# A two-layer transformer trunk with gated feed-forward, mixing and embedding-gate blocks

A Trainium2 kernel in Tile, and a series of changes to it. Each change is traced through the code, then its result is given.

The residual `h` stays in SBUF as eight feature blocks of 512 tokens, and each of the two layers runs `ffn`, `mix`, `ffn` and `ple` on it. Nearly all products with weights are made from three matmuls on high and low parts, by `mm3` or written out in place, and most of the gate and up blocks in `ffn` are formed from sums of weight quarters and token halves. A `Stage` holds gain-scaled but unnormalised copies of `h`; the per-token factor `st.rb` is computed beside the matmuls by `tok` and `bc` and applied to their results. PSUM tiles carry the tags `ps` and `pm`, and many weights stream through the `wraw`, `whi` and `wlo` slots. Data dependencies order the engines; `ffn` keeps the order of the code on every engine, while `mix` and `ple` keep it on the PE only.

## The inputs

The reference program's inputs, by name, type and shape:

~~~text
x: float32 [1, 512, 1024]
p: float32 [2, 1, 512, 256]
positions: int32 [1, 512]
ffn1_norm: float32 [2, 1024]
ffn1_w_gate: float32 [2, 1024, 2816]
ffn1_w_up: float32 [2, 1024, 2816]
ffn1_w_down: float32 [2, 2816, 1024]
mix_norm: float32 [2, 1024]
w_in: float32 [2, 1024, 1744]
mla_q_norm: float32 [2, 384]
mla_w_uq: float32 [2, 384, 768]
mla_kv_norm: float32 [2, 256]
mla_w_ukv: float32 [2, 256, 1024]
mlstm_conv_w: float32 [2, 5, 256]
mlstm_conv_b: float32 [2, 256]
mlstm_w_q: float32 [2, 4, 64, 64]
mlstm_w_k: float32 [2, 4, 64, 64]
mlstm_i_bias: float32 [2, 2, 4]
mlstm_f_bias: float32 [2, 2, 4]
mlstm_head_norm: float32 [2, 256]
mlstm_skip: float32 [2, 256]
fnet_w: float32 [2, 4, 64, 64]
fnet_b: float32 [2, 256]
w_out: float32 [2, 1024, 1024]
ffn2_norm: float32 [2, 1024]
ffn2_w_gate: float32 [2, 1024, 2816]
ffn2_w_up: float32 [2, 1024, 2816]
ffn2_w_down: float32 [2, 2816, 1024]
ple_gate_norm: float32 [2, 1024]
ple_w_gate: float32 [2, 1024, 1024]
ple_w_proj: float32 [2, 256, 1024]
ple_post_norm: float32 [2, 1024]
final_norm: float32 [1024]
~~~

## The kernel

This version passes the check below. Parts that the changes do not touch are left out, as marked.

~~~python
import math
from contextlib import ExitStack
import numpy as np
import concourse.bass as bass
import concourse.tile as tile
from concourse import mybir
from concourse._compat import with_exitstack
F32 = mybir.dt.float32
F32R = mybir.dt.float32r
I32 = mybir.dt.int32
AF = mybir.ActivationFunctionType
ALU = mybir.AluOpType
AX = mybir.AxisListType
P = 128
L = 2
D = 1024
T = 512
NT = T // P
NK = D // P
DFF = 2816
NF = DFF // P
QL = 384
KVL = 256
NH = 4
PLE = 256
EPS = 1e-6
HALF = T // 2
LEAD = 5
H = T // 2
PLAIN = 3
PLAIN0 = 4
GROUPS = (5, 4, 4, 4, 5)
NA = max(GROUPS) + 1
QD = 6
NB = HALF + 2
CHUNK = 8 * P
MLA_SCALE = (128 + 64) ** -0.5
_G = {}
# ... lines 39 to 43 left out
GW = _off
NG = L * GW + 8
C_ID = 0
C_ID2 = C_ID + P
C_DFT = C_ID2 + 64
C_INV = C_DFT + 2 * P
C_SGN = C_INV + 1
C_N = C_SGN + 1
TWO_PI = 2.0 * math.pi
# ... lines 53 to 55 left out
CH = {}
_n = 0
def _chunks(name, count):
    global _n
    CH[name] = _n
    _n += count
# ... lines 62 to 75 left out
NCH = _n
@with_exitstack
def trunk(ctx: ExitStack, tc, xT, pT, pos, W, gains, cst, dftc, out):
    nc = tc.nc
    pools = lambda name, bufs, **kw: ctx.enter_context(tc.tile_pool(name=name, bufs=bufs, **kw))
# ... lines 81 to 86 left out
    def bank(tag="ps"):
        return ps.tile([P, T], F32, tag=tag, name=tag)
    mm = nc.tensor.matmul
    V, S, G = nc.vector, nc.scalar, nc.gpsimd
    gv = cp.tile([P, NG], F32, name="gv")
    nc.gpsimd.dma_start(gv, gains)
    cs = cp.tile([P, C_N], F32, name="cs")
    ident = cs[:, C_ID:C_ID + P]
    ones = cp.tile([P, 1], F32, name="ones")
    V.memset(ones, 1.0)
    ident2 = cp.tile([P, 64], F32R, name="ident2")
    def late_constants():
        S.copy(ident2, cs[:, C_ID2:C_ID2 + 64])
    def gcol(l, name, i=0):
        o, _ = _G[name]
        c = l * GW + o + i
        return gv[:, c:c + 1]
    def lo_of(lo, x, hi):
        V.tensor_tensor(lo, x, hi.bitcast(F32), op=ALU.subtract)
    def split(hi, lo, x):
        S.copy(hi, x)
        lo_of(lo, x, hi)
    ahead = {}
    def stream(l, c, width=CHUNK):
        if (l, c) in ahead:
            return ahead.pop((l, c))
        raw = wp.tile([P, width], F32, tag="wraw", name="wraw", bufs=2)
        nc.sync.dma_start(raw, W[l, c, :, 0:width])
        hi = wp.tile([P, width], F32R, tag="whi", name="whi")
        lo = wp.tile([P, width], F32R, tag="wlo", name="wlo")
        split(hi, lo, raw)
        return hi, lo
    def stream_pieces(l, c, n):
        raw = wp.tile([P, CHUNK], F32, tag="wraw", name="wraw", bufs=2)
        hi = wp.tile([P, CHUNK], F32R, tag="whi", name="whi")
        lo = wp.tile([P, CHUNK], F32R, tag="wlo", name="wlo")
        for i in range(n):
# ... lines 124 to 126 left out
            yield hi, lo
    def mm3(o, wh, wl, xh, xl, first, last):
        mm(o, wh, xh, start=first, stop=False)
        mm(o, wh, xl, start=False, stop=False)
        mm(o, wl, xh, start=False, stop=last)
    def rsqrt(y, v, n):
        s = sp.tile([P, n], I32, tag="rs_i", name="rs_i")
        V.tensor_single_scalar(s, v.bitcast(I32), 1, op=ALU.arith_shift_right)
        g = sp.tile([P, n], I32, tag="rs_g", name="rs_g")
        V.tensor_scalar(g, s, -1.0, 1597463007.0, op0=ALU.mult, op1=ALU.add)
        g = g.bitcast(F32)
        for i in range(3):
            a = sp.tile([P, n], F32, tag="rs_a", name="rs_a")
            V.scalar_tensor_tensor(a, g, -0.5, g, op0=ALU.mult, op1=ALU.mult)
            V.tensor_tensor(a, a, v, op=ALU.mult)
            t = y if i == 2 else sp.tile([P, n], F32, tag="rs_y", name="rs_y")
            V.scalar_tensor_tensor(t, a, 1.5, g, op0=ALU.add, op1=ALU.mult)
            g = t
    class Norm:
        def __init__(self, n):
            self.n, self.acc, self.sqs = n, None, []
        def square(self, x):
            if self.acc is None:
                self.acc = sp.tile([P, T], F32, tag="sqacc", name="sqacc")
                S.activation(self.acc, x, AF.Square)
                self.sqs.append(None)
            else:
                sq = sp.tile([P, T], F32, tag="sq", name="sq", bufs=1)
                S.activation(sq, x, AF.Square)
                self.sqs.append(sq)
        def sum(self):
            sq = self.sqs.pop(0)
            if sq is not None:
                V.tensor_tensor(self.acc, self.acc, sq, op=ALU.add)
        def add(self, x):
            self.square(x)
            self.sum()
        def tok(self, by=None, pt=None):
            pt = bank("pm") if pt is None else pt
            for c in range(NT):
                mm(pt[:, c:c + 1], self.acc[:, c * P:(c + 1) * P], ones, start=True, stop=True)
            var = sp.tile([P, NT], F32, tag="var", name="var")
            r = sp.tile([P, NT], F32, tag="rtok", name="rtok", bufs=4)
            if by is None:
                V.tensor_scalar(var, pt[:, 0:NT], 1.0 / self.n, EPS, op0=ALU.mult, op1=ALU.add)
            else:
                V.scalar_tensor_tensor(var, pt[:, 0:NT], 1.0 / self.n, by, op0=ALU.mult, op1=ALU.mult)
                V.tensor_tensor(var, var, by, op=ALU.mult)
                V.tensor_scalar(var, var, EPS, None, op0=ALU.add)
            rsqrt(r, var, NT)
            if by is not None:
                V.tensor_tensor(r, r, by, op=ALU.mult)
            return r
        def bc(self, r, scale=1.0, pb=None):
            pb = bank("pm") if pb is None else pb
            for c in range(NT):
                nc.tensor.transpose(pb[:, c * P:(c + 1) * P], r[:, c:c + 1].to_broadcast([P, P]), ident)
            rb = sp.tile([P, T], F32, tag="rbc", name="rbc", bufs=3)
            S.activation(rb, pb, AF.Copy, scale=scale)
            return rb
    cosT = cp.tile([P, T], F32, name="cosT")
    sinT = cp.tile([P, T], F32, name="sinT")
    def rope_tables():
        def tile(tag, dt=F32, bufs=None):
            return sp.tile([P, T], dt, tag=tag, name="rope", bufs=bufs)
# ... lines 192 to 219 left out
    h = hp.tile([P, NK, T], F32, name="h")
    class Stage:
        def __init__(self, g):
            self.g, self.norm = g, Norm(D)
            self.hi, self.lo = [None] * NK, [None] * NK
        def chunk(self, m, norm=True):
            self.high(m, norm)
            self.low(m, norm)
        def high(self, m, norm=True):
            xh = xp.tile([P, T], F32R, tag="xh", name="xh", bufs=NK)
            S.activation(xh, h[:, m], AF.Copy, scale=self.g(m))
            self.hi[m] = xh
            if norm:
                self.norm.square(h[:, m])
        def low(self, m, norm=True):
            xl = xp.tile([P, T], F32R, tag="xl", name="xl", bufs=NK)
            V.scalar_tensor_tensor(xl, h[:, m], self.g(m), self.hi[m].bitcast(F32), op0=ALU.mult, op1=ALU.subtract)
            self.lo[m] = xl
            if norm:
                self.norm.sum()
        def tok(self):
            self.rt = self.norm.tok()
        def bc(self):
            self.rb = self.norm.bc(self.rt)
    def blocks(o, hi, lo, st, base=0, ks=range(NK)):
        for k in ks:
            b = slice((base + k) * P, (base + k + 1) * P)
            mm3(o, hi[:, b], lo[:, b], st.hi[k], st.lo[k], k == 0, k == NK - 1)
    def ffn(l, cgu, cd, st, nxt, first=False, late=False):
        with tc.tile_pool(name="ap", bufs=1) as ap, tc.manual_schedule():
            items, clock = [], [0.0]
            def item(us, run, tasks=()):
                items.append((clock[0], run, tasks))
                clock[0] += us
            def tile(tag, bufs, shape, dt=F32):
                return ap.tile([P] + shape, dt, tag=tag, name=tag, bufs=bufs)
            def qd(name="qd", dt=F32):
                return tile("qd", QD, [T], dt)
            def qa():
                return tile("qa", 4, [T])
            def pw():
                return tile("pw", 6, [2, T], F32R)
            LAST = NF - GROUPS[-1]
            acts = {}
            def act(f):
                if f not in acts:
                    acts[f] = tile("ah", NA, [T], F32R), tile("al", NA, [T], F32R)
                return acts[f]
            class Chunk:
                def __init__(self, c):
                    self.c, self.raw, self.hi, self.lo = c, None, None, None
                    if (l, c) in ahead:
                        self.hi, self.lo = ahead.pop((l, c))
                def load(self):
                    if self.raw is None and self.hi is None:
                        self.raw = wp.tile([P, CHUNK], F32, tag="wraw", name="wraw", bufs=2)
                        nc.sync.dma_start(self.raw, W[l, self.c])
                def high(self, n=1):
                    if self.hi is None:
                        self.load()
                        self.hi = wp.tile([P, CHUNK], F32R, tag="whi", name="whi")
                        for i in range(n):
                            b = slice(i * CHUNK // n, (i + 1) * CHUNK // n)
                            S.copy(self.hi[:, b], self.raw[:, b])
                def low(self):
                    if self.lo is None:
                        self.high()
                        self.lo = wp.tile([P, CHUNK], F32R, tag="wlo", name="wlo")
                        lo_of(self.lo, self.raw, self.hi)
                def tasks(self, n=1, lead=12.0):
                    def prep():
                        self.high(n)
                        self.low()
                    return [(lead + 6.0, self.load), (lead, prep)]
            np0 = PLAIN0 if first else PLAIN
            Th, Tl = [], []
            xgs, ts, side = {}, {}, []
            def step():
                for x in list(side):
                    if next(x, None) is None:
                        side.remove(x)
# ... lines 301 to 319 left out
            def combined(i):
                xg, t = xgs.pop(i), ts[i]
                V.scalar_tensor_tensor(t[:, 2], t[:, 0], -1.0, xg[:, 1, H:T], op0=ALU.mult, op1=ALU.subtract)
                V.scalar_tensor_tensor(t[:, 3], t[:, 2], -1.0, xg[:, 1, 0:H], op0=ALU.mult, op1=ALU.subtract)
            def combined_high(i):
                Th.append(tile("th", 4, [4, H], F32R))
                S.copy(Th[i], ts[i])
            def combined_low(i):
                Tl.append(tile("tl", 4, [4, H], F32R))
                lo_of(Tl[i], ts.pop(i), Th[i])
            def gate(f):
                side.append(gated(f))
                next(side[-1])
            pairs = []
            chunks = [Chunk(cgu + n) for n in range(2 * np0)]
            norm_bank = []
            def tok():
                norm_bank.append(bank("pm"))
                st.rt = st.norm.tok(pt=norm_bank[0])
            def bc():
                st.rb = st.norm.bc(st.rt, pb=norm_bank[0])
            def plain(n, ks=range(NK)):
                if n % 2 == 0 and 0 in ks:
                    pairs.append((bank("ps"), bank("pm")))
                blocks(pairs[n // 2][n % 2], chunks[n].hi, chunks[n].lo, st, ks=ks)
            def beside(n):
                if n + 2 < 2 * np0:
                    chunks[n + 2].high()
                if n + 1 < 2 * np0:
                    chunks[n + 1].low()
            def opening(n):
                def run():
# ... lines 352 to 366 left out
                    if n == 4:
                        bc()
                return run
            def opening2():
# ... lines 371 to 380 left out
                for i in range(2):
                    combined_low(i)
                tok()
                chunks[3].high()
            def later(n):
                def run():
# ... lines 387 to 389 left out
                        quarters(2)
                        quarters(3)
                    if n in (2, 3):
                        combined(n)
                        combined_high(n)
                    step()
                    if late and n == 5:
                        step()
                    for f in (range(n - 3, n - 2), {4: (0, 1), 5: (2,)}.get(n, ()))[late]:
                        if f >= 0:
                            gate(f)
                    if n in (2, 3):
                        combined_low(n)
                    if n == 2 + late:
                        bc()
                return run
            loads = lambda n: [(18.0, chunks[n].load)]
            if first:
                for n in range(2 * np0):
                    item(5.6, opening(n), loads(n))
            else:
                def prepare():
                    for n in range(2):
                        chunks[n].high()
                        chunks[n].low()
# ... lines 415 to 417 left out
            U = {}
            def parts(u, src):
                p = U[u]["w", src] = pw()
                S.copy(p[:, 0], U[u][src])
                lo_of(p[:, 1], U[u][src], p[:, 0])
            def load(u, name, half, add=None):
                up = W[l, cgu + 2 * u + 1]
                gate = W[l, cgu + 2 * u]
                def dma():
                    U[u][name] = qd()
                    nc.sync.dma_start(U[u][name], up[:, half * T:(half + 1) * T])
                def acc():
                    nc.gpsimd.dma_start(U[u][name], up[:, T:2 * T] if add == "A22" else gate[:, 0:T],
                                        accum_op=ALU.add)
                return [(24.0, dma), (17.0, acc)] if add else [(17.0, dma)]
# ... lines 433 to 439 left out
            def right(name):
                if name in ("B11", "B21", "B22"):
                    k0, c = {"B11": (0, 0), "B21": (4, 0), "B22": (4, H)}[name]
                    return [(st.hi[k0 + i][:, c:c + H], st.lo[k0 + i][:, c:c + H]) for i in range(4)]
                j = ("T1", "T3", "T2", "T4").index(name)
                return [(Th[i][:, j], Tl[i][:, j]) for i in range(4)]
            def product(u, o, wh, wl, name, first):
                for i, (bh, bl) in enumerate(right(name)):
                    b = slice(i * P, (i + 1) * P)
                    for j, (x, y) in enumerate(((wh, bh), (wh, bl), (wl, bh))):
                        mm(U[u][o], x[:, b], y, start=first and i + j == 0, stop=i == 3 and j == 2,
                           skip_group_check=not first)
            def small(tag):
                return tile(tag, 2, [H])
            h1, h2 = slice(0, H), slice(H, T)
            def finish(u):
                d = U[u]
                S.activation(d["g2"], d["g2"], AF.Silu)
                G.tensor_tensor(d["g2"], d["g2"], d["c22"], op=ALU.mult)
            def finish2(u):
                d = U.pop(u)
                ah, al = act(u)
                split(ah[:, h2], al[:, h2], d["g2"])
# ... lines 463 to 474 left out
                def run():
                    d = U[u]
                    d["E"] = bank("ps")[:, 0:H]
                    p = d["w", "S1"]
                    product(u, "E", p[:, 0], p[:, 1], "T1", True)
                    step()
                def prep():
                    parts(u, "S1")
                    sums(u)
                return run, load(u, "S1", 0, "A22") + [(7.0, prep)]
            def p2(u, after=None):
                def run():
                    d = U[u]
                    d["A"] = bank("pm")[:, 0:H]
                    hi, lo = d["gate"].hi, d["gate"].lo
                    product(u, "A", hi[:, T:2 * T], lo[:, T:2 * T], "B21", True)
                    V.tensor_tensor(d["g1"], d["g1"], d["A"], op=ALU.add)
                    G.tensor_tensor(d["g1"], d["g1"], st.rb[:, h1], op=ALU.mult)
                    step()
                    if after is not None:
                        finish2(after)
                return run, []
            def p6(u):
                def run():
                    d = U[u]
                    p = d["w", "S2"]
                    product(u, "B", p[:, 0], p[:, 1], "T2", False)
                    d["g2"] = small("g2")
                    S.copy(d["g2"], d["B"])
                return run, [(7.0, lambda: parts(u, "S2"))]
            def p7(u, after=None):
                def run():
                    d = U[u]
                    p = d["w", "S3"]
                    product(u, "B", p[:, 0], p[:, 1], "T3", False)
                    d["c22"] = small("c22")
                    S.copy(d["c22"], d["B"])
                    V.scalar_tensor_tensor(d["c22"], d["E"], -1.0, d["c22"], op0=ALU.mult, op1=ALU.subtract)
                    S.activation(d["g1"], d["g1"], AF.Silu)
                    if u >= LAST:
                        G.tensor_tensor(d["g1"], d["g1"], st.rb[:, h1], op=ALU.mult)
                        G.tensor_tensor(d["c22"], d["c22"], st.rb[:, h2], op=ALU.mult)
                    if after is not None:
                        finish(after)
                return run, load(u, "S3", 0, "A11") + [(7.0, lambda: parts(u, "S3"))]
            def p4(u):
                def run():
                    d = U[u]
                    p = d["w", "A22"]
                    product(u, "B", p[:, 0], p[:, 1], "T4", False)
                    V.scalar_tensor_tensor(d["g1"], d["B"], -1.0, d["g1"], op0=ALU.mult, op1=ALU.mult)
                    ah, al = act(u)
                    split(ah[:, h1], al[:, h1], d["g1"])
                return run, load(u, "A22", 1) + [(7.0, lambda: parts(u, "A22"))]
            def p3(u):
                def run():
                    d = U[u]
                    p = d["w", "S4"]
                    product(u, "E", p[:, 0], p[:, 1], "B22", False)
                    V.tensor_tensor(d["g2"], d["g2"], d["E"], op=ALU.add)
                    G.tensor_tensor(d["g2"], d["g2"], st.rb[:, h2], op=ALU.mult)
                return run, [(7.0, lambda: parts(u, "S4"))]
            pys = {}
            def flush(m, last):
                y = pys.pop(m)
                if not last:
                    py, y = y, qa()
                    V.tensor_tensor(y, py, st.rb, op=ALU.mult)
                V.scalar_tensor_tensor(h[:, m], y, 0.5, h[:, m], op0=ALU.mult, op1=ALU.add)
                if last:
                    nxt.high(m)
                    if m:
                        nxt.low(m - 1)
                    if m == NK - 1:
                        nxt.low(m)
            def down(f0, nf, pieces, last):
                ws = {}
                for m, a, b in pieces:
                    tasks, new = [], []
                    for j in range((m * nf + a) // 8, (m * nf + b - 1) // 8 + 1):
                        if j not in ws:
                            ws[j] = Chunk(cd + f0 + j)
                            tasks += ws[j].tasks(lead=8.0)
                    def run(m=m, a=a, b=b):
                        if a == 0:
                            pys[m] = bank("pm" if m % 2 or last and m < 4 else "ps")
                        for i in range(a, b):
                            w = ws[(m * nf + i) // 8]
                            c = slice((m * nf + i) % 8 * P, ((m * nf + i) % 8 + 1) * P)
                            mm3(pys[m], w.hi[:, c], w.lo[:, c], *acts[f0 + i], i == 0, i == nf - 1)
                        if b == nf:
                            flush(m, last)
                    yield 0.7 * (b - a), run, tasks
            def put(us, rt):
                item(us, *rt)
            SL = 1.434
# ... lines 571 to 613 left out
    def mix(l, st, nxt):
        with tc.tile_pool(name="mp", bufs=1) as mp, tc.manual_schedule(engines={mybir.EngineType.PE}):
            SLOTS = {"t2": 5, "tm": 3, "w1": 6, "sx": 4, "cx": 4, "m": 8, "hs": 2, "lat": 10}
            def t2(name, tag="t2", dt=F32):
                return mp.tile([P, T], dt, tag=tag, name=name, bufs=SLOTS[tag])
            def pair(name, tag):
                return t2(name + "h", tag, F32R), t2(name + "l", tag, F32R)
            def xpair():
                return (xp.tile([P, T], F32R, tag="xh", name="xh", bufs=NK),
                        xp.tile([P, T], F32R, tag="xl", name="xl", bufs=NK))
            def inT(i, tag="ps"):
                wh, wl = stream(l, CH["inT"] + i)
                pt = bank(tag)
                blocks(pt, wh, wl, st)
                return pt
            ys = [None] * NK
            def tokens(first, n, width, after=()):
                per = -(-NK // n)
                pns = [bank() for _ in range(NT)]
                for k in range(NK):
                    if k % per == 0:
                        wh, wl = stream(l, first + k // per, width * min(per, NK - k))
                    b = slice((k % per) * width, (k % per + 1) * width)
                    for c in range(NT):
                        ts = slice(c * P, (c + 1) * P)
                        xh, xl, pn = st.hi[k][:, ts], st.lo[k][:, ts], pns[c][:, 0:width]
                        mm(pn, xh, wh[:, b], start=k == 0, stop=False)
                        mm(pn, xh, wl[:, b], start=False, stop=False)
                        mm(pn, xl, wh[:, b], start=False, stop=k == NK - 1)
                    if k in after:
                        after[k]()
                return pns
            va = mp.tile([P, NT, NH, 65], F32, name="va")
            V.memset(va[:, :, :, 64:65], 1.0)
            g16 = mp.tile([P, NT, 16], F32, name="g16")
            o = l * GW + _G["ifb"][0]
            pns = tokens(CH["inN"], 3, 272)
            st.tok()
            pmx = [inT(0, "pm")]
            st.bc()
            pmx.append(inT(1, "pm"))
            for c in range(NT):
                V.scalar_tensor_tensor(g16[:, c], pns[c][:, 256:272], st.rt[:, c:c + 1], gv[:, o:o + 16],
                                       op0=ALU.mult, op1=ALU.add)
                S.activation(va[:, c, :, 0:64], pns[c][:, 0:256].rearrange("p (h d) -> p h d", d=64), AF.Copy,
                             scale=st.rt[:, c:c + 1])
            f8 = g16[:, :, 8:16]
            na = mp.tile([P, NT, 8], F32, name="na")
            V.scalar_tensor_tensor(na, f8, -1.0, f8, op0=ALU.mult, op1=ALU.min)
            S.activation(na, na, AF.Exp)
            S.activation(na, na, AF.Ln, bias=1.0)
            gp = mp.tile([P, NT, 2, 2, 32], F32, name="gp")
            V.memset(gp, 0.0)
            V.tensor_copy(gp[:, :, 0, :, 0:4], g16[:, :, 0:8].rearrange("p c (d h) -> p c d h", d=2))
            for d in range(2):
                V.scalar_tensor_tensor(gp[:, :, 1, d, 0:4], f8[:, :, 4 * d:4 * d + 4], 0.0, na[:, :, 4 * d:4 * d + 4],
                                       op0=ALU.min, op1=ALU.subtract)
            def row(name):
                return t2(name, "w1")[0:64]
            zrow = row("zrow")[:, 0:P]
            V.memset(zrow, 0.0)
            pq = bank("pm")
            for c in range(NT):
                nc.tensor.transpose(pq[:, c * P:(c + 1) * P], gp[:, c].rearrange("p q d h -> p (q d h)"), ident)
            iT, lfT = row("iT"), row("lfT")
            S.copy(iT, pq[0:64])
            S.copy(lfT, pq[64:128])
            mT, bT = row("mT"), row("bT")
            for d in range(2):
# ... lines 683 to 688 left out
            mprev = mp.tile([64, NT], F32, name="mprev")
# ... lines 690 to 694 left out
            blm = mp.tile([64, NT], F32, name="blm")
            V.tensor_tensor(blm[0:32], b3[0:32, :, P - 1], m3[0:32, :, P - 1], op=ALU.subtract)
            V.tensor_tensor(blm[32:64], b3[32:64, :, 0], m3[32:64, :, 0], op=ALU.subtract)
            dec = mp.tile([64, NT], F32, name="dec")
            V.tensor_tensor(dec, blm, mprev, op=ALU.add)
            S.activation(dec, dec, AF.Exp)
            rhl = mp.tile([P, T], F32R, name="rhl")
            qa, qb = t2("qa"), t2("qb")
            V.tensor_tensor(iT, iT, bT, op=ALU.subtract)
            V.tensor_tensor(bT, bT, mT, op=ALU.subtract)
            S.copy(rhl[0:64], bT)
            lo_of(rhl[64:128], bT, rhl[0:64])
            V.tensor_scalar(qb[0:64], mT, -1.0, None, op0=ALU.mult)
            for q, z, w in ((qa, iT, blm), (qb[64:128], bT, mprev)):
                V.tensor_tensor(q[0:64].rearrange("p (c t) -> p c t", t=P), z.rearrange("p (c t) -> p c t", t=P),
                                w.unsqueeze(2).to_broadcast([64, NT, P]), op=ALU.add)
            def latent_in(pt, nm, fs, tag):
                f = t2("lat", tag)
                S.copy(f, pt)
                nm.add(pt)
                fs.append(f)
            def latent_out(fs, rb, gname):
                out = []
                for j, f in enumerate(fs):
                    V.scalar_tensor_tensor(f, f, gcol(l, gname, j), rb, op0=ALU.mult, op1=ALU.mult)
                    out.append(pair("lat", "lat"))
                    split(*out[j], f)
                return out
            def halves_swapped(src):
                rot = t2("rot")
                for q in range(4):
                    nc.scalar.dma_start(rot[32 * q:32 * q + 32], src[32 * (q ^ 1):32 * (q ^ 1) + 32])
                return rot
            def rope(src, rot):
                V.tensor_tensor(src, src, cosT, op=ALU.mult)
                V.tensor_tensor(rot, rot, sinT, op=ALU.mult)
                V.tensor_tensor(src, src, rot, op=ALU.add)
            nk, fk, nq, fq = Norm(KVL), [], Norm(QL), []
            for i in (4, 5):
                latent_in(inT(i), nk, fk, "t2")
            pkr = inT(6)
            cols = []
            for n, z in ((1, qa), (2, qb)):
                pq = bank("pm")
                w = 64 * n
                for c in range(NT):
                    nc.tensor.transpose(pq[:, c * w:(c + 1) * w], z[0:w, c * P:(c + 1) * P], ident[0:w, 0:w])
                src = pq[:, 0:NT * w].rearrange("p (c a d h) -> p c a d h", a=n, d=2, h=32)[:, :, :, :, 0:4]
                for a in range(n):
                    dst = mp.tile([P, NT, 2, 4], F32, name="col%d%d" % (n, a))
                    S.activation(dst, src[:, :, a], AF.Exp)
                    cols.append(dst)
            wsN, emN, wstN = cols
            pq = bank("pm")
            for c in range(NT):
                nc.tensor.transpose(pq[:, c * 64:(c + 1) * 64], iT[:, c * P:(c + 1) * P], ident[0:64, 0:64])
            colN = mp.tile([P, NT, 2, 4], F32, name="colN")
            V.tensor_copy(colN, pq[:, 0:NT * 64].rearrange("p (c d h) -> p c d h", d=2, h=32)[:, :, :, 0:4])
            pd = bank("pm")
            for j in range(4):
                for e in range(2):
# ... lines 756 to 758 left out
            decN = mp.tile([P, 4, NT], F32, name="decN")
# ... lines 760 to 821 left out
            warm = sp.tile([P, 1], F32, tag="mxs", name="warm", bufs=4)
            S.activation(warm, xc[1][:, 0:1], AF.Exp, scale=0.0)
            def gate_out(j):
                pt = inT(2 + j)
                s = t2("sg", "sx")
                V.tensor_tensor(s, pt, st.rb, op=ALU.mult)
                sg.append(s)
            Cst = [mp.tile([P, NT, 2, 65], F32, name="cst%d" % j) for j in range(2)]
            blk = mp.tile([P, 6, 2, 65], F32, name="blk")
            tis = mp.tile([P, 6, 2, 65], F32, name="tis")
# ... lines 832 to 871 left out
            def decay(hd, d):
                pr = bank("ps")
                mm(pr, ident2[:, 32 * d + hd:32 * d + hd + 1].to_broadcast([P, P]), rhl, start=True, stop=True)
                E = t2("E", "tm")
# ... lines 876 to 884 left out
            def outputs(hd, d):
                j, e = hd // 2, hd % 2
                if d == 0:
                    hNs[hd] = mp.tile([P, 2, NT, 65], F32, tag="hN", name="hN", bufs=2)
# ... lines 889 to 900 left out
                den = sp.tile([P, 2, NT], F32, tag="den", name="den")
# ... lines 902 to 911 left out
            def spectral_weights():
                dh, dl = [], []
                for i in range(2):
                    raw = wp.tile([P, NT * NB], F32, tag="wraw", name="wraw", bufs=2)
                    nc.sync.dma_start(raw, dftc[i])
                    a = wp.tile([P, NT * NB], F32R, tag="whi", name="whi")
                    b = wp.tile([P, NT * NB], F32R, tag="wlo", name="wlo")
# ... lines 919 to 941 left out
            def over_features(j, i):
                mb = slice((2 * j + i) * P, (2 * j + i + 1) * P)
                uh, ul = us[j, i]
                pe = E2[j, i] = bank()
                mm3(pe[:, 0:NB], mhl[0][:, mb], mhl[1][:, mb], uh[:, 0:NB], ul[:, 0:NB], True, True)
# ... lines 947 to 958 left out
            def head_norm():
                ssq = sp.tile([P, 4 * NT], F32, tag="ssq", name="ssq")
# ... lines 961 to 966 left out
                rr = sp.tile([P, 4 * NT], F32, tag="rr", name="rr")
# ... lines 968 to 972 left out
            def gated_out(j):
# ... lines 974 to 980 left out
                split(*ys[4 + j], y)
            def up(wh, wl, base, src):
                pt = bank()
                for j in range(len(src)):
                    b = slice((base + j) * P, (base + j + 1) * P)
                    mm3(pt, wh[:, b], wl[:, b], src[j][0], src[j][1], j == 0, j == len(src) - 1)
                return pt
            kqs, qr, vs, probs, turned, pys = [], [], [], {}, {}, {}
            def ups(hd, w=None):
                wh, wl = w or stream(l, CH["ukq"] + hd, 640)
                k, q = xpair(), xpair()
                split(*k, up(wh, wl, 0, ck))
                split(*q, up(wh, wl, 2, cq))
                kqs.append((k, q))
            def rotary(i):
                wh, wl = stream(l, CH["uqr"] + i, 384)
                pt = up(wh, wl, 0, cq)
                f = t2("f")
                S.copy(f, pt)
                return f, halves_swapped(f)
            def rotated(f, rot):
                rope(f, rot)
                for e in range(2):
# ... lines 1004 to 1017 left out
            def score(hd, c):
# ... lines 1019 to 1024 left out
                mx = sp.tile([P, 1], F32, tag="mxs", name="mxs", bufs=4)
                V.tensor_reduce(mx, pS, axis=AX.X, op=ALU.max, negate=True)
                pr = t2("prob", "m")
                sm = sp.tile([P, 1], F32, tag="sms", name="sms", bufs=4)
# ... lines 1029 to 1035 left out
            def turn(hd, kt):
                pt = bank()
                for c in range(NT):
                    nc.tensor.transpose(pt[:, c * P:(c + 1) * P], probs[hd, c][:, kt * P:(kt + 1) * P], ident)
                turned[hd, kt] = pair("p", "t2")
                split(*turned[hd, kt], pt)
# ... lines 1042 to 1049 left out
            def output(m, ks, po=None):
                if po is None:
                    po = bank("pm" if m % 2 else "ps")
                    wos[m] = stream(l, CH["out"] + m)
                wh, wl = wos[m]
                for k in ks:
                    b = slice(k * P, (k + 1) * P)
                    mm3(po, wh[:, b], wl[:, b], ys[k][0], ys[k][1], k == 6, k == 3)
                if k == 3:
                    V.tensor_tensor(h[:, m], h[:, m], po, op=ALU.add)
                    nxt.chunk(m)
                return po
# ... lines 1062 to 1119 left out
            for i, (hd, c) in enumerate(pairs):
# ... lines 1121 to 1131 left out
                if i in (1, 5):
                    ups(2 + i // 4)
                if hd == 3 and c in (0, 2):
                    po = output(0, (6, 7, 4, 5) if c == 0 else (0, 1, 2), po)
            apply(*pairs[-1])
            po1 = output(1, (6, 7, 4, 5, 0, 1, 2))
            output(0, (3,), po)
            output(1, (3,), po1)
            for m in range(2, NK):
                output(m, (6, 7, 4, 5, 0, 1, 2, 3))
    def ple(l, st, nxt):
        with tc.tile_pool(name="pp", bufs=2) as pp, tc.manual_schedule(engines={mybir.EngineType.PE}):
            raw = wp.tile([P, 2 * T], F32, tag="wraw", name="wraw", bufs=2)
            nc.sync.dma_start(raw, pT[l])
            ph = wp.tile([P, 2 * T], F32R, tag="whi", name="whi")
            pl = wp.tile([P, 2 * T], F32R, tag="wlo", name="wlo")
            split(ph, pl, raw)
            nm = Norm(D)
            es = []
            wj = None
            for m in range(NK):
                if m % 4 == 0:
                    wj = stream(l, CH["proj"] + m // 4)
                pe = bank("pm" if m % 2 else "ps")
                for j in range(2):
                    b = slice((2 * (m % 4) + j) * P, (2 * (m % 4) + j + 1) * P)
                    mm3(pe, wj[0][:, b], wj[1][:, b], ph[:, j * T:(j + 1) * T], pl[:, j * T:(j + 1) * T], j == 0, j == 1)
                e = pp.tile([P, T], F32, tag="e", name="e", bufs=NK)
                S.copy(e, pe)
                nm.add(e)
                es.append(e)
            def gate(i, pg, ts):
                t = pp.tile([P, T], F32, tag="t", name="t")[:, ts]
                V.tensor_tensor(t, pg, st.rb[:, ts], op=ALU.mult)
                S.activation(t, t, AF.Sigmoid)
                V.tensor_tensor(t, t, es[i][:, ts], op=ALU.mult)
                V.tensor_tensor(h[:, i, ts], h[:, i, ts], t, op=ALU.add)
            def post(r, pb=None):
                rb = nm.bc(r, pb=pb)
                for i in range(NK):
                    V.scalar_tensor_tensor(es[i], es[i], gcol(l, "post", i), rb, op0=ALU.mult, op1=ALU.mult)
            if nxt is not None:
                pgs = []
                for m in range(NK):
                    gh, gl = stream(l, CH["gate"] + m)
                    pgs.append(bank("pm" if m % 2 else "ps"))
                    blocks(pgs[m], gh, gl, st)
                    if m == 0:
                        st.tok()
                        r = nm.tok()
                    if m == 1:
                        st.bc()
                        post(r)
                    for i in ((), (), (0, 1, 2), (m,))[min(m, 3)]:
                        gate(i, pgs[i], slice(0, T))
                        nxt(i)
                return
            def fg(m):
                return gv[:, L * GW + m:L * GW + m + 1]
# ... lines 1191 to 1193 left out
            def final_tok(b):
                pt = bank("pm")
                for c in range(NT // 2):
                    cs2 = slice(c * P, (c + 1) * P)
                    mm(pt[:, c:c + 1], accs[b][:, cs2], ones, start=True, stop=False)
                    for i, sq in enumerate(sqs[b]):
                        mm(pt[:, c:c + 1], sq[:, cs2], ones, start=False, stop=i == 1)
                var = sp.tile([P, NT], F32, tag="var", name="var")[:, 0:NT // 2]
                V.tensor_scalar(var, pt[:, 0:NT // 2], 1.0 / D, EPS, op0=ALU.mult, op1=ALU.add)
                r = sp.tile([P, NT], F32, tag="rtok", name="rtok", bufs=4)
                rsqrt(r[:, 0:NT // 2], var, NT // 2)
                rs.append(r)
            def final_out(b):
                pb = bank("pm")
                for c in range(NT // 2):
                    nc.tensor.transpose(pb[:, c * P:(c + 1) * P], rs[b][:, c:c + 1].to_broadcast([P, P]), ident)
                pb = pb[:, 0:T // 2]
                for i, (m, n) in enumerate(((0, 4), (4, 7), (7, 8))):
                    x = h[:, m:n, half[b]]
                    if n < NK:
                        V.tensor_tensor(x, x, pb.unsqueeze(1).to_broadcast([P, n - m, T // 2]), op=ALU.mult)
                    else:
                        V.scalar_tensor_tensor(x[:, 0], x[:, 0], fg(m), pb, op0=ALU.mult, op1=ALU.mult)
                    (nc.scalar if i % 2 else nc.sync).dma_start(out[:, m:n, half[b]], x)
            for b in range(2):
                pgs = []
                acc = pp.tile([P, T // 2], F32, tag="acc", name="acc")
                accs.append(acc)
                for m in range(NK):
                    if b == 0:
                        raw = pp.tile([P, CHUNK], F32, tag="gr", name="gr", bufs=3)
                        nc.sync.dma_start(raw, W[l, CH["gate"] + m])
                        gw.append((pp.tile([P, CHUNK], F32R, tag="gh", name="gh", bufs=NK),
                                   pp.tile([P, CHUNK], F32R, tag="gl", name="gl", bufs=NK)))
                        split(*gw[m], raw)
                    pgs.append(bank("pm" if m % 2 else "ps")[:, 0:T // 2])
                    for k in range(NK):
                        kb = slice(k * P, (k + 1) * P)
                        mm3(pgs[m], gw[m][0][:, kb], gw[m][1][:, kb], st.hi[k][:, half[b]], st.lo[k][:, half[b]],
                            k == 0, k == NK - 1)
                    if b == 0 and m in (0, 3):
                        norm_banks.append(bank("pm"))
                    if b == 0 and m == 0:
                        st.rt = st.norm.tok(pt=norm_banks[0])
                    if b == 0 and m == 3:
                        st.rb = st.norm.bc(st.rt, pb=norm_banks[0])
                        r = nm.tok(pt=norm_banks[1])
                    if b == 0 and m == 5:
                        post(r, norm_banks[1])
                    if b == 1 and m == 4:
                        final_tok(0)
                    if b == 1 and m == 6:
                        final_out(0)
                    for i in (range(6) if m == 5 else range(max(6, m), m + 1)) if b == 0 else (m,):
                        gate(i, pgs[i], half[b])
                        sq = acc if i == 0 else pp.tile([P, T // 2], F32, tag="sq", name="sq")
                        S.activation(sq, h[:, i, half[b]], AF.Square)
                        if i < NK - 1:
                            S.activation(h[:, i, half[b]], h[:, i, half[b]], AF.Copy, scale=fg(i))
                        if i >= NK - 2:
                            sqs[b].append(sq)
                        elif i:
                            V.tensor_tensor(acc, acc, sq, op=ALU.add)
            final_tok(1)
            final_out(1)
    def stage(l, name):
        return Stage(lambda m: gcol(l, name, m))
    st = stage(0, "ffn1")
    c = CH["f1gu"]
    pieces = stream_pieces(0, c, 4)
    for m in range(NK):
        nc.scalar.dma_start(h[:, m], xT[:, m])
        st.chunk(m, norm=False)
        if m < 4:
            ahead[0, c] = next(pieces)
        if m in (3, 5):
            ahead[0, c + m // 2] = stream(0, c + m // 2)
    nc.scalar.dma_start(cs, cst)
    for m in range(NK):
        st.norm.add(h[:, m])
    for l in range(L):
        s_mix, s_f2, s_pl = stage(l, "mix"), stage(l, "ffn2"), stage(l, "pleg")
        ffn(l, CH["f1gu"], CH["f1d"], st, s_mix, l == 0, l > 0)
        mix(l, s_mix, s_f2)
        ffn(l, CH["f2gu"], CH["f2d"], s_f2, s_pl)
        st = stage(l + 1, "ffn1") if l + 1 < L else None
        ple(l, s_pl, st and st.chunk)
def _lhs(w):
    k, m = w.shape
    return w.reshape(k // P, P, m // P, P).transpose(2, 1, 0, 3).reshape(m // P, P, k)
def _rhs(w):
    k, n = w.shape
    return w.reshape(k // P, P, n).transpose(1, 0, 2).reshape(P, -1)
def _cols(v):
    return v.reshape(-1, P).T
def _pack(a):
    W = np.zeros((L, NCH, P, CHUNK), np.float32)
    gains = np.zeros((P, NG), np.float32)
    for l in range(L):
        def put(name, i, blk):
            W[l, CH[name] + i, :, :blk.shape[1]] = blk
        for n in ("1", "2"):
            g, u = _lhs(a[f"ffn{n}_w_gate"][l]), _lhs(a[f"ffn{n}_w_up"][l])
            for f in range(NF):
                put(f"f{n}gu", 2 * f, g[f])
                put(f"f{n}gu", 2 * f + 1, u[f])
            d = _lhs(a[f"ffn{n}_w_down"][l]).reshape(NK, P, NF, P).transpose(1, 0, 2, 3)
            f0 = 0
            for nf in GROUPS:
                blk = d[:, :, f0:f0 + nf].reshape(P, nf, CHUNK)
                for i in range(nf):
# ... lines 1305 to 1355 left out
def _constants():
    cst = np.zeros((P, C_N), np.float64)
    cst[:, C_ID:C_ID + P] = np.eye(P)
    cst[:, C_ID2:C_ID2 + 64] = np.tile(np.eye(64), (2, 1))
# ... lines 1360 to 1372 left out
def kernel(**inputs):
# ... lines 1374 to 1387 left out
    args = [nc.dram_tensor(f"in_{n}", v.shape, mybir.dt.from_np(v.dtype), kind="ExternalInput").ap()
            for n, v in arrays.items()]
    args.append(nc.dram_tensor("out_0", (P, NK, T), F32, kind="ExternalOutput").ap())
# ... lines 1391 to 1396 left out
~~~

## The check

Each version is built for the chip and then run in the instruction-level simulator with its race detector on. The run must end, and the outputs must be finite and agree with the reference within bounds. A version can fail by a data race (a PSUM bank conflict among them), a semaphore race, a deadlock, NaN or inf, wrong values, a read of memory that it has not written, or a refusal by the build. The simulator fills memory that was never written with NaN and refuses most reads of bytes that still belong to an earlier tile. Tile gives a tile its slot at its first write; tiles of one tag take their slots in the order in which the code first writes them, while other ready work may be reordered; a deadlock over slots is found when the kernel is built.

## Change 1, to the kernel above

~~~diff
--- before.py
+++ after.py
@@ -245,7 +245,7 @@
         for k in ks:
             b = slice((base + k) * P, (base + k + 1) * P)
             mm3(o, hi[:, b], lo[:, b], st.hi[k], st.lo[k], k == 0, k == NK - 1)
-    def ffn(l, cgu, cd, st, nxt, first=False, late=False):
+    def ffn(l, cgu, cd, st, nxt, first=False):
         with tc.tile_pool(name="ap", bufs=1) as ap, tc.manual_schedule():
             items, clock = [], [0.0]
             def item(us, run, tasks=()):
@@ -393,14 +393,11 @@
                         combined(n)
                         combined_high(n)
                     step()
-                    if late and n == 5:
-                        step()
-                    for f in (range(n - 3, n - 2), {4: (0, 1), 5: (2,)}.get(n, ()))[late]:
-                        if f >= 0:
-                            gate(f)
+                    if n > 2:
+                        gate(n - 3)
                     if n in (2, 3):
                         combined_low(n)
-                    if n == 2 + late:
+                    if n == 2:
                         bc()
                 return run
             loads = lambda n: [(18.0, chunks[n].load)]
@@ -1231,20 +1228,20 @@
                         kb = slice(k * P, (k + 1) * P)
                         mm3(pgs[m], gw[m][0][:, kb], gw[m][1][:, kb], st.hi[k][:, half[b]], st.lo[k][:, half[b]],
                             k == 0, k == NK - 1)
-                    if b == 0 and m in (0, 3):
+                    if b == 0 and m in (0, 2):
                         norm_banks.append(bank("pm"))
                     if b == 0 and m == 0:
                         st.rt = st.norm.tok(pt=norm_banks[0])
-                    if b == 0 and m == 3:
+                    if b == 0 and m == 2:
                         st.rb = st.norm.bc(st.rt, pb=norm_banks[0])
                         r = nm.tok(pt=norm_banks[1])
-                    if b == 0 and m == 5:
+                    if b == 0 and m == 3:
                         post(r, norm_banks[1])
+                    if b == 1 and m == 2:
+                        final_tok(0)
                     if b == 1 and m == 4:
-                        final_tok(0)
-                    if b == 1 and m == 6:
                         final_out(0)
-                    for i in (range(6) if m == 5 else range(max(6, m), m + 1)) if b == 0 else (m,):
+                    for i in ((), (), (), (0, 1, 2, 3), (m,))[min(m, 4)] if b == 0 else (m,):
                         gate(i, pgs[i], half[b])
                         sq = acc if i == 0 else pp.tile([P, T // 2], F32, tag="sq", name="sq")
                         S.activation(sq, h[:, i, half[b]], AF.Square)
@@ -1273,7 +1270,7 @@
         st.norm.add(h[:, m])
     for l in range(L):
         s_mix, s_f2, s_pl = stage(l, "mix"), stage(l, "ffn2"), stage(l, "pleg")
-        ffn(l, CH["f1gu"], CH["f1d"], st, s_mix, l == 0, l > 0)
+        ffn(l, CH["f1gu"], CH["f1d"], st, s_mix, l == 0)
         mix(l, s_mix, s_f2)
         ffn(l, CH["f2gu"], CH["f2d"], s_f2, s_pl)
         st = stage(l + 1, "ffn1") if l + 1 < L else None
~~~

The change drops `late` from `ffn`, so every non-first `ffn` calls `bc()` and `gate` at the earlier steps, and it moves the last `ple` pass's norm, `post`, `gate`, `final_tok` and `final_out` calls earlier. Two things are to be checked: whether the `pm` and `ps` banks free in time for the second `norm_banks` tile and `pgs`, and whether `sqs[0]` is complete and still held when `final_tok(0)` reads it.

Both tags come from `ps.tile` in `bank` with no `bufs` of their own, so they have equally many slots, and `tokens` in `mix` holds four `ps` banks open at once, so `pm` has at least four slots. Now `norm_banks[0]` has its last reader in `bc` at `m == 2`; with `pgs[1]`, `norm_banks[1]` and `pgs[3]` that makes four even if none is freed. `ps` holds two there, where it held up to three. The gates at `m == 3` follow `post` and free `pgs[0]` to `pgs[3]`.

For `b == 0` the new list visits each `i` from 0 to 7 once. `acc` collects 0 to 5, and `sqs[0]` gets the tiles of 6 and 7, which fill both `sq` slots of `pp`. The second pass's Square at `i == 1` must wait for a slot. Only the PE order is fixed, and `final_tok(0)` at `m == 2` needs nothing from that Square, so it reads both tiles and frees them.

In `later`, the steps are those that a false `late` already gave both second `ffn` calls.

Verdict: it passes the check.

Result: the version passed the check.

## Change 2, to the kernel above

~~~diff
--- before.py
+++ after.py
@@ -393,14 +393,11 @@
                         combined(n)
                         combined_high(n)
                     step()
-                    if late and n == 5:
-                        step()
-                    for f in (range(n - 3, n - 2), {4: (0, 1), 5: (2,)}.get(n, ()))[late]:
-                        if f >= 0:
-                            gate(f)
+                    if n > 2:
+                        gate(n - 3)
                     if n in (2, 3):
                         combined_low(n)
-                    if n == 2 + late:
+                    if n == 2:
                         bc()
                 return run
             loads = lambda n: [(18.0, chunks[n].load)]
@@ -511,9 +508,6 @@
                     S.copy(d["c22"], d["B"])
                     V.scalar_tensor_tensor(d["c22"], d["E"], -1.0, d["c22"], op0=ALU.mult, op1=ALU.subtract)
                     S.activation(d["g1"], d["g1"], AF.Silu)
-                    if u >= LAST:
-                        G.tensor_tensor(d["g1"], d["g1"], st.rb[:, h1], op=ALU.mult)
-                        G.tensor_tensor(d["c22"], d["c22"], st.rb[:, h2], op=ALU.mult)
                     if after is not None:
                         finish(after)
                 return run, load(u, "S3", 0, "A11") + [(7.0, lambda: parts(u, "S3"))]
~~~

The change makes `later` call `gate` and `bc()` at the same steps whatever `late` is, and removes from `p7` the two multiplications by `st.rb` for `u >= LAST`. Two things are to be checked: whether `st.rb` is written before any gate started at `n == 3` reads it, and whether the last group's contribution to `h` carries the `st.rb` factor exactly once.

`later(2)` calls `bc()`, which sets `st.rb`, and `later(3)` makes the first `gate` call. For a false `late` the old lines gave the same steps: `range(n - 3, n - 2)` is the one value `n - 3`, kept when it is not negative, and `2 + late` is 2. Both second `ffn` calls already ran that order, so `st.rb` is written before any gate reads it.

`Stage.high` copies `h` scaled only by its gain, so the gate product and the up product each need the token factor. `p2` and `p3` multiply `g1` and `g2` by `st.rb` before Silu, which serves the gate. The up factor comes in `flush`, but only under `if not last`. For the last group, `LAST` is 22 - 5 = 17, and the removed lines of `p7` carried it: on `g1`, which `p4` multiplies by `d["B"]`, and on `c22`, which `finish` multiplies into `g2`.

Blocks 17 to 21 now enter `h` with an unnormalised up product in every `ffn`, so the values are wrong.

Verdict: it gives wrong values.

Result: the version gave wrong values.

~~~text
output 0 (1, 512, 1024): relative error 1.395e+00 (under 2e-2 is asked for); farthest at (0, 481, 982): -26.829586029052734 for 30.302169799804688
~~~

## Change 3, on top of change 1

~~~diff
--- before.py
+++ after.py
@@ -644,11 +644,8 @@
             V.memset(va[:, :, :, 64:65], 1.0)
             g16 = mp.tile([P, NT, 16], F32, name="g16")
             o = l * GW + _G["ifb"][0]
-            pns = tokens(CH["inN"], 3, 272)
-            st.tok()
-            pmx = [inT(0, "pm")]
-            st.bc()
-            pmx.append(inT(1, "pm"))
+            pns = tokens(CH["inN"], 3, 272, {3: st.tok, 6: st.bc})
+            pmx = [inT(j, "pm") for j in range(2)]
             for c in range(NT):
                 V.scalar_tensor_tensor(g16[:, c], pns[c][:, 256:272], st.rt[:, c:c + 1], gv[:, o:o + 16],
                                        op0=ALU.mult, op1=ALU.add)
@@ -720,7 +717,7 @@
             def halves_swapped(src):
                 rot = t2("rot")
                 for q in range(4):
-                    nc.scalar.dma_start(rot[32 * q:32 * q + 32], src[32 * (q ^ 1):32 * (q ^ 1) + 32])
+                    S.copy(rot[32 * q:32 * q + 32], src[32 * (q ^ 1):32 * (q ^ 1) + 32])
                 return rot
             def rope(src, rot):
                 V.tensor_tensor(src, src, cosT, op=ALU.mult)
~~~

The change runs `st.tok` and `st.bc` inside the `tokens` loop, after blocks 3 and 6, and replaces the four DMAs of `halves_swapped` by ScalarE copies between partition quadrants. Two things are to be checked: whether `S.copy` may read `src` and write `rot` at different start partitions, and whether the norm's matmuls and transposes leave the open accumulations in `pns` intact.

Each `S.copy` in `halves_swapped` has one input and one output of 32 partitions, starting at multiples of 32. The Trainium skill (SBUF — State Buffer) describes an operand as its own start address with steps, beside one channel count, so the two starts may differ. `S.copy(lfT, pq[64:128])` already does this, since `lfT` is a `[0:64]` view. `q ^ 1` gives the sources 1, 0, 3, 2, all of `rot` is written, and the in-place write of `src` in `rope` follows these reads by dependency.

`pns` is four `ps` banks, open from `k == 0` to `k == 7`. `tok` and `bc` take `pm` banks, a tag with its own slots. The Trainium skill (PSUM — Partial Sum Buffer) states that a starting matmul clears status bits only in the bank it writes, so the bits of `pns` survive. The norm's sum was finished by the last `flush` calls of the preceding `ffn`, so neither call waits for `tokens`. Each norm bank is freed by one read, leaving `pm` to the two `inT` calls.

Verdict: it passes the check.

Result: the version passed the check.

## Change 4, on top of change 3

~~~diff
--- before.py
+++ after.py
@@ -533,10 +533,8 @@
                 return run, [(7.0, lambda: parts(u, "S4"))]
             pys = {}
             def flush(m, last):
-                y = pys.pop(m)
-                if not last:
-                    py, y = y, qa()
-                    V.tensor_tensor(y, py, st.rb, op=ALU.mult)
+                y = qa()
+                V.tensor_tensor(y, pys.pop(m), st.rb, op=ALU.mult)
                 V.scalar_tensor_tensor(h[:, m], y, 0.5, h[:, m], op0=ALU.mult, op1=ALU.add)
                 if last:
                     nxt.high(m)
~~~

The change makes `flush` multiply the down-projection result by `st.rb` into a `qa` tile for every group, the last included, before adding it to `h`. Two things are to be checked: whether a `qa` slot is free at each of the last group's flushes in the manual schedule, and whether the last group's sum reaches `flush` without the `st.rb` factor already in it.

`y = qa()` is first written by `V.tensor_tensor(y, pys.pop(m), st.rb, op=ALU.mult)` and read only by the `V.scalar_tensor_tensor` on the next line. `nxt.high` and `nxt.low` read `h`, never `y`. Each flush therefore holds one of the four `qa` slots across two neighbouring VectorE instructions, the same use that the earlier groups' flushes make. The slots hold.

The operands of the last group are made differently from the others. `LAST` is 22 - 5 = 17, and for `u >= LAST`, `p7` multiplies `g1` after Silu by `st.rb[:, h1]` and `c22` by `st.rb[:, h2]`. `p4` then forms the first token half from `g1` and `d["B"]`, and `finish` the second from `g2` and `c22`, so the activations of blocks 17 to 21 already carry the up product's token factor. The down projection sums over features and leaves each token's factor in place.

`flush` now multiplies that sum by `st.rb` again. The last five blocks enter `h` with the square of the factor, in every `ffn`, and the values are wrong.

Verdict: it gives wrong values.

Result: the version gave wrong values.

~~~text
output 0 (1, 512, 1024): relative error 5.809e-01 (under 2e-2 is asked for); farthest at (0, 147, 36): 20.310043334960938 for -9.466978073120117
~~~

## Change 5, to the kernel above

~~~diff
--- before.py
+++ after.py
@@ -1140,7 +1140,7 @@
             for m in range(2, NK):
                 output(m, (6, 7, 4, 5, 0, 1, 2, 3))
     def ple(l, st, nxt):
-        with tc.tile_pool(name="pp", bufs=2) as pp, tc.manual_schedule(engines={mybir.EngineType.PE}):
+        with tc.tile_pool(name="pp", bufs=2) as pp:
             raw = wp.tile([P, 2 * T], F32, tag="wraw", name="wraw", bufs=2)
             nc.sync.dma_start(raw, pT[l])
             ph = wp.tile([P, 2 * T], F32R, tag="whi", name="whi")
@@ -1156,6 +1156,10 @@
                 for j in range(2):
                     b = slice((2 * (m % 4) + j) * P, (2 * (m % 4) + j + 1) * P)
                     mm3(pe, wj[0][:, b], wj[1][:, b], ph[:, j * T:(j + 1) * T], pl[:, j * T:(j + 1) * T], j == 0, j == 1)
+                if m == 3:
+                    st.tok()
+                if m == 6:
+                    st.bc()
                 e = pp.tile([P, T], F32, tag="e", name="e", bufs=NK)
                 S.copy(e, pe)
                 nm.add(e)
~~~

The change removes `manual_schedule` for the PE from `ple`, and adds `st.tok()` and `st.bc()` calls at `m == 3` and `m == 6` of the projection loop while keeping the later ones. Two things are to be checked: whether the `pm` and `ps` banks can always be freed under the scheduler's own PE order, and whether the repeated calls leave `st.rt` and `st.rb` correct within their `rtok` and `rbc` slots.

Each bank in `ple` is released by reads that follow its matmuls: `S.copy(e, pe)`, the `var` line of `tok` or `final_tok`, the `S.activation` of `bc`, the first multiplication of `gate`, or the multiplications of `final_out`. Tile keeps the matmuls into one bank of a tile in the order of the code on the PE, so the column groups of `final_tok` cannot interleave. First writes within a tag keep the order of the code, so no later `pgs` takes a slot ahead of a norm bank. The largest `pm` set is `pgs[1]`, `pgs[3]`, `norm_banks[1]` and `pgs[5]`; `bank` gives both tags the slot count of one pool, and `tokens` in `mix` holds four `ps` banks at once, so the slots are there. The added `tok` stands beside one unread `pm` bank, and the added `bc` beside a `ps` one. A second-pass Square waiting for a `sq` slot holds no bank, because `gate` read `pg` before it.

`tok` only reads `self.acc`, which the preceding `ffn` completed, so both calls give the same numbers. The first `st.rt` is last read by the `bc` at `m == 6`, and the first `st.rb` is replaced before any `gate` reads it. After that, at most two `rtok` tiles of four and two `rbc` tiles of three are needed together.

Verdict: it passes the check.

Result: the version passed the check.

## Change 6, on top of change 1

~~~diff
--- before.py
+++ after.py
@@ -259,7 +259,6 @@
                 return tile("qa", 4, [T])
             def pw():
                 return tile("pw", 6, [2, T], F32R)
-            LAST = NF - GROUPS[-1]
             acts = {}
             def act(f):
                 if f not in acts:
@@ -508,9 +507,6 @@
                     S.copy(d["c22"], d["B"])
                     V.scalar_tensor_tensor(d["c22"], d["E"], -1.0, d["c22"], op0=ALU.mult, op1=ALU.subtract)
                     S.activation(d["g1"], d["g1"], AF.Silu)
-                    if u >= LAST:
-                        G.tensor_tensor(d["g1"], d["g1"], st.rb[:, h1], op=ALU.mult)
-                        G.tensor_tensor(d["c22"], d["c22"], st.rb[:, h2], op=ALU.mult)
                     if after is not None:
                         finish(after)
                 return run, load(u, "S3", 0, "A11") + [(7.0, lambda: parts(u, "S3"))]
~~~

The change deletes the constant `LAST` and the two multiplications by `st.rb` that `p7` applied to `g1` and `c22` for `u >= LAST`. Two things are to be checked: whether no remaining line of `ffn` uses `LAST`, and whether the last group's sum has its `st.rb` factor applied once, given that `flush` multiplies by `st.rb` only when `last` is false.

In the printed lines `LAST` stands in its definition and in the condition `if u >= LAST` of `p7`. Both are deleted together, so no printed line of `ffn` is left with the name.

`Stage.high` and `Stage.low` split `h` times its gain, without the norm, so every product built from `st.hi` and `st.lo` lacks the token factor. The gate product gets it in `p2` and `p3`, where `g1` and `g2` are multiplied by `st.rb` before Silu. The up product is `d["B"]` in `p4` and `c22` in `p7`, and neither line scales it. In the first four groups `flush` supplies the factor after the down projection, through `V.tensor_tensor(y, py, st.rb, op=ALU.mult)`. In the last group `flush` takes `pys.pop(m)` as it is and adds half of it to `h`.

The deleted multiplications of `g1` and `c22` were the factor for that group, five blocks from 22 - 5 = 17 on. Its count is now zero, so these blocks add unnormalised up values to `h` in all four `ffn` calls, and the values are wrong.

Verdict: it gives wrong values.

Result: the version gave wrong values.

~~~text
output 0 (1, 512, 1024): relative error 1.395e+00 (under 2e-2 is asked for); farthest at (0, 481, 982): -26.829586029052734 for 30.3026065826416
~~~
